# A change to a kernel

A Trainium2 kernel in Tile for eight cores. Each change is traced through the code before it is run; then its result is given, and at the end why.

## The inputs

From the reference program:

~~~python
D_MODEL = 1024
BATCH = 1
SEQ = 1024
DEPTH = 1
CHUNK = 64
Q_BLOCK = 128
HEAD_DIM = 64
MIX_WIDTH = D_MODEL
A_WIDTH = MIX_WIDTH // 2
B_WIDTH = MIX_WIDTH - A_WIDTH
A_HEADS = A_WIDTH // HEAD_DIM
B_HEADS = B_WIDTH // HEAD_DIM
KV_LATENT = 128
IDX_HEADS = 4
IDX_DIM = 32
TOPK_MAX = 256
NUM_BUCKETS = 32
MAX_DISTANCE = 128
ROPE_BASE = 10000.0
RMS_EPS = 1e-6
GN_EPS = 1e-5
FFN_HIDDEN = ((-(-(8 * D_MODEL) // 3) + 255) // 256) * 256
IN_SIZES = [A_WIDTH, KV_LATENT, IDX_HEADS * IDX_DIM, IDX_DIM, IDX_HEADS,
            B_WIDTH, B_WIDTH, B_WIDTH, B_WIDTH]
IN_WIDTH = sum(IN_SIZES)
IN_OFFSETS = [int(o) for o in np.cumsum(IN_SIZES)[:-1]]
kernel_name = "hybrid_dsa_retention_chunk_causal"
_drawn_inputs = setup_float32
def setup_float32(seed: int = 0) -> dict:
    key = jax.random.key(0)
    ks = jax.random.split(key, 20)
    f32 = jnp.float32
    def nrm(k, shape, fan_in):
        return jax.random.normal(k, shape, f32) * fan_in ** -0.5
    def gain(k, shape):
        return 1.0 + 0.02 * jax.random.normal(k, shape, f32)
    return {
        "x": jax.random.normal(ks[0], (BATCH, SEQ, D_MODEL), f32),
        "norm1_w": gain(ks[1], (DEPTH, D_MODEL)),
        "w_in": nrm(ks[2], (DEPTH, D_MODEL, IN_WIDTH), D_MODEL),
        "q_norm_w": gain(ks[3], (DEPTH, HEAD_DIM)),
        "k_norm_w": gain(ks[4], (DEPTH, HEAD_DIM)),
        "kv_norm_w": gain(ks[5], (DEPTH, KV_LATENT)),
        "w_uk": nrm(ks[6], (DEPTH, KV_LATENT, HEAD_DIM), KV_LATENT),
        "w_uv": nrm(ks[7], (DEPTH, KV_LATENT, HEAD_DIM), KV_LATENT),
        "rel_bias": 0.1 * jax.random.normal(ks[8], (NUM_BUCKETS, A_HEADS), f32),
        "ret_gn_w": gain(ks[9], (DEPTH, B_WIDTH)),
        "ret_gn_b": 0.02 * jax.random.normal(ks[10], (DEPTH, B_WIDTH), f32),
        "w_out": nrm(ks[11], (DEPTH, MIX_WIDTH, D_MODEL), MIX_WIDTH),
        "norm2_w": gain(ks[12], (DEPTH, D_MODEL)),
        "w_gate": nrm(ks[13], (DEPTH, D_MODEL, FFN_HIDDEN), D_MODEL),
        "w_up": nrm(ks[14], (DEPTH, D_MODEL, FFN_HIDDEN), D_MODEL),
        "w_down": nrm(ks[15], (DEPTH, FFN_HIDDEN, D_MODEL), FFN_HIDDEN),
    }
def setup_float32(seed=0):
    import zlib
    import numpy as np
    out = dict(_drawn_inputs(seed))
    spreads = {}
    factors = {'q_norm_w': 8.0,
     'k_norm_w': 8.0,
     'kv_norm_w': 8.0,
     'rel_bias': 8.0,
     'ret_gn_w': 31.586,
     'ret_gn_b': 29.857,
     'norm2_w': 13.065}
    for name, (base, spread) in spreads.items():
        noise = np.random.default_rng([zlib.crc32(name.encode()), seed]).standard_normal(out[name].shape)
        drawn = base * np.exp(spread * noise) if base else spread * noise
        out[name] = __import__('jax').numpy.asarray(drawn.astype(out[name].dtype))
    for name, factor in factors.items():
        out[name] = (out[name] * factor).astype(out[name].dtype)
    return out
def setup_inputs():
    return {k: jnp.asarray(v).astype(jnp.bfloat16) for k, v in setup_float32(0).items()}
~~~

## The kernel

This version passes the check below. Parts that the changes do not touch are left out, as marked.

~~~python
import numpy as np
import ml_dtypes
import concourse.bass as bass
import concourse.tile as tile
from concourse import mybir
from concourse.libnrt import PhysicalAddress, get_dma_mask_from_physical, logical_to_physical_core_id
A = mybir.AluOpType
F = mybir.ActivationFunctionType
AX = mybir.AxisListType
f32 = mybir.dt.float32
bf16 = mybir.dt.bfloat16
RG = [list(range(8))]
EPS = 1e-6
GN_EPS = 1e-5
NEG = -1.0e30
BAD = -1.0e9
RAMP = 0.9e-24
NPASS = 9
NF = 2816
def input_shard_spec():
    return {"x": (None, ("core_a", "core_b", "hbm"), None)}
def _tables():
    p = np.arange(128)
    lg = np.log1p(-(2.0 ** (-5.0 - np.arange(8))))
    t = np.arange(1024)
# ... lines 26 to 46 left out
    for r in range(8):
        base[r] = -c[None] * RAMP
        base[r][:, c < (7 - r) * 128] = BAD
        base[r][:64, 960:] = BAD
    ident = np.eye(128)
    i = np.arange(128)
    D = np.zeros((128, 8, 128))
    for h in range(8):
        D[:, h] = np.where(i[None] >= p[:, None], np.exp((i[None] - p[:, None]).clip(0) * lg[h]), 0) / 8.0
    QD = np.zeros((128, 4, 128))
    for pr in range(4):
        QD[:, pr] = np.exp((i[None] + 1) * lg[2 * pr + p // 64][:, None])
    cb = np.concatenate([ident, ident[::-1], D.reshape(128, -1), QD.reshape(128, -1), np.kron(np.eye(2), np.eye(64) - 1 / 64)], 1).astype(ml_dtypes.bfloat16)
    rel = np.arange(383) - 255
    nn = np.abs(rel)
# ... lines 62 to 68 left out
    oh[:, 384:384 + 383] = oh[:, 382::-1]
    return per, base.reshape(1024, 1024), cb, oh.astype(ml_dtypes.bfloat16)
def _route(logical, phys, node):
    rank = logical % 8
    on = [logical_to_physical_core_id(logical - rank + r, node, trn_type="TRN2") for r in range(8)]
    assert on[rank] == phys
    masks = [get_dma_mask_from_physical(p, on[0]) for p in on]
    return rank, PhysicalAddress.from_phys(on[0], node_id=node), masks[rank], sum(bin(m).count("1") for m in masks[1:])
def kernel(tc, ins, outs):
    nc = tc.nc
    V, S, G, T, SP = nc.vector, nc.scalar, nc.gpsimd, nc.tensor, nc.sync
# ... lines 80 to 84 left out
    tb_d = nc.dram_tensor("t_bias", [8, 768], bf16, kind="Internal")
# ... lines 86 to 90 left out
    def bvec(name, n):
        ap = ins[name]
        return bass.AP(ap.tensor if hasattr(ap, "tensor") else ap, 0, [[0, 128], [1, n]])
    def dep(a, b, sync=True):
        tc.add_manual_dep(
            a.ins, b.ins.name,
            mybir.DependencyInfo(
                mybir.DependencyClass.Sync if sync else mybir.DependencyClass.NoSync,
                mybir.DependencyReason.DATA), reason="order")
    with tc.sbuf_pool(name="wbig", bufs=1) as WP, tc.sbuf_pool(name="per", bufs=1) as P, \
            tc.sbuf_pool(name="wk", bufs=2) as K, tc.psum_pool(name="ps", bufs=1) as PS:
        def pa(name):
            return PS.tile([128, 1024], f32, name=name, tag="A", bufs=2)
        def pb(name, shape, dt=f32):
            return PS.tile(shape, dt, name=name, tag="B", bufs=2)
        def pr_(name, shape, dt=f32):
            return PS.tile(shape, dt, name=name, tag="R", bufs=2)
        NT = [(0, 512), (512, 1024), (1024, 1536), (1536, 2048), (2048, 2560), (2560, 2816)]
        U0 = 45632
        O0 = U0 + 45056
        WIN = WP.tile([128, 8, 2852], bf16, name="WIN", offset=0)
        WOUT = WP.tile([128, 8, 1024], bf16, name="WOUT", offset=O0)
        WU = [WP.tile([128, 8, b - a], bf16, name="WU%d" % i, offset=U0 + i * 8192) for i, (a, b) in enumerate(NT)]
        WG = [WP.tile([128, 8, b - a], bf16, name="WG%d" % i, offset=i * 8192) for i, (a, b) in enumerate(NT)]
        WDA = [WP.tile([128, 16, 256], bf16, name="WDA%d" % c, offset=(c // 2) * 8192 + (U0 if c % 2 else 0)) for c in range(4)]
        WDB = [WP.tile([128, 6, 256], bf16, name="WDB%d" % c, offset=16384 + (c % 2) * 3072 + (U0 if c // 2 else 0)) for c in range(4)]
        LB = WP.tile([128, 8, 1024], bf16, name="LB", offset=U0 + 24576)
        PC = [(0, 256), (256, 512), (512, 768), (768, 1024)]
        EVO = [WP.tile([128, 8, b - a], bf16, name="EVO%d" % i, offset=O0 + a * 16) for i, (a, b) in enumerate(PC)]
        with tc.manual_schedule(engines={mybir.EngineType.PE, mybir.EngineType.Activation, mybir.EngineType.DVE, mybir.EngineType.Pool}):
            def rsq(out, in0, add, tmp, n=1):
                V.tensor_scalar(out=tmp, in0=in0, scalar1=add, scalar2=None, op0=A.add)
                G.tensor_tensor(out=out, in0=tmp, in1=mh[:, 0:n], op=A.pow)
            last = [None]
            def ld(out, in_, gate=None):
                d = SP.dma_start(out=out, in_=in_)
                if last[0] is not None:
                    dep(d, last[0], False)
                if gate is not None:
                    dep(d, gate)
                last[0] = d
                return d
            def ldw(src, a, b, gate=None):
                return ld(WIN[:, :, a:b], src[:, :, a:b], gate)
            x = P.tile([128, 1024], bf16, name="x")
            ld(x[:], ins["x"][0])
            cb = P.tile([128, 1920], bf16, name="cb")
            cbi = P.tile([128, 128], bf16, name="cbi")
            S.dma_start(out=cbi[:], in_=cb_d[:, 0:128])
            vec = P.tile([8, 128], bf16, name="vec")
            vec2 = P.tile([9, 128], bf16, name="vec2")
            ld(vec[0:8, :], ins["norm1_w"][0].rearrange("(k p) -> k p", p=128))
            S.dma_start(out=vec2[0:8, :], in_=ins["norm2_w"][0].rearrange("(k p) -> k p", p=128))
            S.dma_start(out=vec2[8:9, :], in_=ins["kv_norm_w"][0:1, :])
            wz = K.tile([128, 512], bf16, name="wz", tag="pe")
            V.memset(wz[:], 0.0)
            mh = P.tile([128, 8], f32, name="mh")
            V.memset(mh[:], -0.5)
            act0 = P.tile([128, 1], f32, name="act0")
            S.activation(out=act0[:], in_=mh[:, 0:1], func=F.Exp)
            ldw(w_in, 512, 804)
            wkv = P.tile([128, 128], bf16, name="wkv")
            ld(wkv[:, 0:64], ins["w_uk"][0])
            ld(wkv[:, 64:128], ins["w_uv"][0])
            pid_sp = SP.partition_id()
            per = P.tile([128, 144], f32, name="per")
            ld(per[:], per_d[bass.ds(pid_sp * 128, 128), :])
            base = K.tile([128, 1024], f32, name="base", tag="sc")
            ld(base[:], base_d[bass.ds(pid_sp * 128, 128), :])
            ldw(w_in, 0, 512)
            knw = P.tile([128, 64], bf16, name="knw")
            ld(knw[:], bvec("k_norm_w", 64))
            rb = P.tile([32, 8], bf16, name="rb")
            ld(rb[:], ins["rel_bias"][:, :])
            oh = K.tile([32, 768], bf16, name="oh", tag="zf2")
            ld(oh[:], oh_d[:, :])
            qnw = P.tile([128, 64], bf16, name="qnw")
            ld(qnw[:], bvec("q_norm_w", 64))
            ld(WIN[:, 0:2, 1316:1828], w_in[:, 0:2, 1316:1828])
            ident = cbi[:]
            flip = cb[:, 128:256]
            Dt = cb[:, 256:1280]
            QDt = cb[:, 1280:1792]
            Ct = cb[:, 1792:1920]
            EVIK = P.tile([96, 15, 128], bf16, name="EVIK", tag="evik")
            EVK = P.tile([128, 15, 194], bf16, name="EVK", tag="evk")
            EVU = P.tile([128, 8, 256], bf16, name="EVU", tag="evu")
            ones = P.tile([128, 128], bf16, name="ones")
# ... lines 179 to 182 left out
            skv = P.tile([128, 194], bf16, name="skv")
            kaug = P.tile([128, 128], bf16, name="kaug")
            qaug = P.tile([128, 8, 128], bf16, name="qaug")
# ... lines 186 to 191 left out
            pid0 = P.tile([128, 1], f32, name="pid0")
            V.tensor_copy(out=pid0[:], in_=mh[:, bass.ds(pid_v, 1)])
            tt = P.tile([128, 2 * NPASS + 2], f32, name="tt")
            ab = P.tile([128, 2 * NPASS + 2], f32, name="ab")
            pm2 = P.tile([128, 2 * NPASS], f32, name="pm2")
            for k in range(NPASS):
                w = 2.0 ** -(k + 2)
                V.memset(pm2[:, 2 * k:2 * k + 1], w if k < NPASS - 1 else 2 * w)
                V.memset(pm2[:, 2 * k + 1:2 * k + 2], -w if k < NPASS - 1 else 0.0)
            pwz = pr_("pwz", [128, 512])
            for i in range(8):
                T.matmul(pwz[:], lhsT=wz[:, 0:128], rhs=wz[:], start=True, stop=True)
            junk = K.tile([128, 1024], bf16, name="junk", tag="junk", bufs=1)
            st = P.tile([128, 64], f32, name="st")
            S.activation(out=junk[:], in_=x[:], func=F.Square, scale=1.0 / 32, accum_out=st[:, 0:1])
            rstd = st[:, 1:2]
            epsv = st[:, 2:3]
            rsq(rstd, st[:, 0:1], EPS, st[:, 12:13])
            V.tensor_scalar(out=epsv, in0=st[:, 0:1], scalar1=EPS, scalar2=EPS, op0=A.add, op1=A.mult)
            pvec = pr_("pvec", [128, 8], bf16)
            T.transpose(pvec[:], vec[:], ident[0:8, 0:8])
            nv = P.tile([128, 8], f32, name="nv")
            V.tensor_copy(out=nv[:], in_=pvec[:])
            pxt = [pb("pxt%d" % c, [128, 4, 128], bf16) for c in range(2)]
            for k in range(8):
                T.transpose(pxt[k // 4][:, k % 4, :], x[:, k * 128:(k + 1) * 128], ident)
            for i in range(5):
                T.matmul(pwz[:], lhsT=wz[:, 0:128], rhs=wz[:], start=True, stop=True)
            hi = [P.tile([128, 2, 128], bf16, name="hi%d" % k) for k in range(4)]
            lo = [P.tile([128, 2, 128], bf16, name="lo%d" % k) for k in range(4)]
            xtfs = [K.tile([128, 2, 128], f32, name="xtf%d" % k, tag=("rt1", "rt2")[k % 2]) for k in range(4)]
            def x_scale(k):
                V.tensor_tensor(out=xtfs[k][:], in0=pxt[k // 2][:, 2 * (k % 2):2 * (k % 2) + 2, :],
                                in1=nv[:, 2 * k:2 * k + 2].unsqueeze(2).to_broadcast([128, 2, 128]), op=A.mult)
                S.copy(out=hi[k][:], in_=xtfs[k][:])
            def x_low(k, e):
                e.tensor_tensor(out=lo[k][:], in0=xtfs[k][:], in1=hi[k][:], op=A.subtract)
# ... lines 229 to 235 left out
            x_low(3, G)
            def xs(k, both=True):
                return ([hi[k // 2][:, k % 2, :], lo[k // 2][:, k % 2, :]] if both else [hi[k // 2][:, k % 2, :]])
            pvec2 = pb("pvec2", [128, 9], bf16)
            T.transpose(pvec2[:], vec2[:], ident[0:9, 0:9])
            nv2 = P.tile([128, 9], f32, name="nv2")
            V.tensor_copy(out=nv2[:], in_=pvec2[:])
            pct = pr_("pct", [128, 128])
            zi = pb("zi", [128, 164])
            for k in range(8):
                for i, src in enumerate(xs(k)):
                    fl = dict(start=(k == 0 and i == 0), stop=(k == 7 and i == 1))
                    T.matmul(pct[:], lhsT=WIN[:, k, 512:640], rhs=src, **fl)
                    T.matmul(zi[:], lhsT=src, rhs=WIN[:, k, 640:804], **fl)
            ikaug = P.tile([128, 96], bf16, name="ikaug")
            S.activation(out=ikaug[:, 0:64].rearrange("p (a b) -> p a b", a=2), in_=zi[:, 128:160].unsqueeze(1).to_broadcast([128, 2, 32]),
                         func=F.Copy, scale=rstd)
            cth = P.tile([128, 2, 128], bf16, name="cth")
            S.activation(out=cth[:, 0, :], in_=pct[:], func=F.Copy, scale=nv2[:, 8:9])
            V.scalar_tensor_tensor(out=ikaug[:, 64:96], in0=zi[:, 128:160], scalar=rstd, in1=ikaug[:, 0:32], op0=A.mult, op1=A.subtract)
            ziq = P.tile([128, 164], f32, name="ziq")
            S.copy(out=ziq[:], in_=zi[:])
            iqaug = P.tile([128, 4, 96], bf16, name="iqaug")
            iqv = ziq[:, 0:128].rearrange("p (h d) -> p h d", h=4)
            S.copy(out=iqaug[:, :, 0:32], in_=iqv)
            S.copy(out=iqaug[:, :, 64:96], in_=iqv)
            V.scalar_tensor_tensor(out=cth[:, 1, :], in0=pct[:], scalar=nv2[:, 8:9], in1=cth[:, 0, :], op0=A.mult, op1=A.subtract)
            csq = P.tile([128, 128], bf16, name="csq")
            S.activation(out=csq[:], in_=pct[:], func=F.Square, scale=128.0 ** -0.5)
            pwf = pa("pwf")
            def warm(n):
                for i in range(n):
                    T.matmul(pwf[:, 0:512], lhsT=wz[:, 0:128], rhs=wz[:], start=True, stop=True)
            warm(3)
            pik = pr_("pik", [96, 128], bf16)
            T.transpose(pik[:], ikaug[:], ident)
            warm(1)
            sik = P.tile([96, 128], bf16, name="sik")
# ... lines 274 to 280 left out
            for h in range(4):
                T.transpose(piq[:, h, :], iqaug[:, h, :], ident)
            pkv = pr_("pkv", [128, 132])
            T.matmul(pkv[:, 128:129], lhsT=csq[:], rhs=ones[:, 0:1], start=True, stop=True)
            T.matmul(pkv[:, 0:128], lhsT=cth[:, 0, :], rhs=wkv[:], start=True, stop=False)
            T.matmul(pkv[:, 0:128], lhsT=cth[:, 1, :], rhs=wkv[:], start=False, stop=True)
            iqT = P.tile([96, 4, 128], bf16, name="iqT", tag="iqT")
            S.copy(out=iqT[:], in_=piq[:])
# ... lines 289 to 291 left out
            rsq(st[:, 5:6], pkv[:, 128:129], epsv, st[:, 13:14])
            def zmm(ps, a, b, both, ks=range(8)):
                for k in ks:
                    l = xs(k, both)
                    for i, src in enumerate(l):
                        T.matmul(ps, lhsT=src, rhs=WIN[:, k, a:b], start=(k == 0 and i == 0), stop=(k == 7 and i == len(l) - 1))
            zq = pr_("zq", [128, 512])[:]
            zmm(zq, 0, 512, True, range(0, 1))
            ikw = P.tile([96, 8, 128], bf16, name="ikw", tag="ikw")
            V.tensor_copy(out=ikw[:], in_=EVIK[:, bass.ds(pid_v, 8), :])
            iw = ziq[:, 160:164]
            iwp = P.tile([128, 8], f32, name="iwp")
            V.tensor_scalar(out=iwp[:, 0:4], in0=iw, scalar1=0.0, scalar2=None, op0=A.max)
            V.tensor_scalar(out=iwp[:, 4:8], in0=iw, scalar1=0.0, scalar2=None, op0=A.min)
            kq = P.tile([128, 64], f32, name="kq")
# ... lines 307 to 310 left out
            sT_ = K.tile([8, 768], bf16, name="sT_", tag="zf2")
            def bias_row(a):
                pt = pb("ptb", [8, 384])
                T.matmul(pt[:], lhsT=rb[:], rhs=oh[:, a:a + 384], start=True, stop=True)
                S.copy(out=sT_[:, a:a + 384], in_=pt[:])
            def mult(e, out, in0, in1):
                e.tensor_tensor(out=out, in0=in0, in1=in1, op=A.mult)
            kw = P.tile([128, 8, 128], bf16, name="kw")
            vw = P.tile([128, 8, 66], bf16, name="vw", tag="vw")
            kwf = kw[:].rearrange("p a b -> p (a b)")
            ikwf = ikw[:].rearrange("p a b -> p (a b)")
            ss = P.tile([128, 64], f32, name="ss")
            qs = P.tile([128, 24], f32, name="qs")
            qs2 = P.tile([128, 8], f32, name="qs2")
            junk2_ = P.tile([128, 256], bf16, name="junk2_")
            rh = P.tile([128, 1], f32, name="rh")
            cos = P.tile([128, 96], f32, name="cos")
# ... lines 328 to 333 left out
            def score_mm(h):
                pd = pa("pd")
                for c in range(2):
                    T.matmul(pd[:, c * 512:(c + 1) * 512], lhsT=iqT[:, h, :], rhs=ikwf[:, c * 512:(c + 1) * 512], start=True, stop=True)
                rl = K.tile([128, 1024], f32, name="rl", tag="f4")
                S.activation(out=rl[:], in_=pd[:], func=F.Relu, accum_out=st[:, 16 + h:17 + h])
                rls.append(rl)
            def score_acc(h):
                s2t = K.tile([128, 1024], f32, name="s2t", tag="sc")
                V.scalar_tensor_tensor(out=s2t[:], in0=rls[h][:], scalar=iw[:, h:h + 1], in1=scs[-1][:], op0=A.mult, op1=A.add)
                scs.append(s2t)
# ... lines 345 to 362 left out
            BQ = P.tile([128, 8, 256], bf16, name="BQ")
            BQl = ld(BQ[:], bass.AP(tb_d[:, :].tensor, 0, [[1, 128], [768, 8], [1, 256]]))
            qbl = ldw(w_in, 804, 1316, vbl)
            gnw = P.tile([128, 512], bf16, name="gnw", tag="gnw")
            ld(gnw[:], bvec("ret_gn_w", 512))
            gnb = P.tile([128, 512], bf16, name="gnb", tag="gnb")
# ... lines 369 to 379 left out
            zqf = K.tile([128, 512], f32, name="zqf", tag="zf")
# ... lines 381 to 383 left out
            def ldc(out, in_):
                prev.append(ld(out, in_, prev[-2]))
# ... lines 386 to 398 left out
            u = K.tile([128, 1024], f32, name="u", tag="f4")
# ... lines 400 to 404 left out
            def warm2(n):
                for i in range(n):
                    T.matmul(pww[:, 0:512], lhsT=wz[:, 0:128], rhs=wz[:], start=True, stop=True)
            zk = pr_("zk", [128, 512])
            zmm(zk[:], 1316, 1828, False)
            zkf = K.tile([128, 512], f32, name="zkf", tag="zk")
            S.copy(out=zkf[:], in_=zk[:])
            zvt = pr_("zvt", [128, 4, 128])
            for j in range(4):
                for k in range(8):
                    T.matmul(zvt[:, j, :], lhsT=WIN[:, k, 1828 + j * 128:1956 + j * 128], rhs=xs(k, False)[0], start=(k == 0), stop=(k == 7))
            q1 = K.tile([128, 8, 64], f32, name="q1", tag="zf")
            mult(G, q1[:], zqf[:].rearrange("p (h d) -> p h d", h=8), qs[:, 16:24].unsqueeze(2).to_broadcast([128, 8, 64]))
            S.copy(out=qaug[:, :, 1:65], in_=q1[:])
            G.tensor_tensor(out=qaug[:, :, 65:128], in0=q1[:, :, 0:63], in1=qaug[:, :, 1:64], op=A.subtract)
            V.scalar_tensor_tensor(out=nmid, in0=mid, scalar=-1.0, in1=invw, op0=A.mult, op1=A.mult)
            sp = K.tile([128, 1024], f32, name="sp", tag="sc")
            V.scalar_tensor_tensor(out=sp[:], in0=u[:], scalar=0.0, in1=sc[:], op0=A.min, op1=A.add)
            V.tensor_scalar(out=nmid1, in0=nmid, scalar1=1.0, scalar2=None, op0=A.add)
            s16 = P.tile([128, 1024], bf16, name="s16", tag="s16")
            V.tensor_scalar(out=s16[:], in0=sp[:], scalar1=invw, scalar2=nmid, op0=A.mult, op1=A.add)
            nsp = K.tile([128, 1024], f32, name="nsp", tag="f4")
            def rot(zsrc, dst, e):
                zz = zsrc.rearrange("p (h t d) -> p h t d", h=8, t=2)
                t1 = K.tile([128, 512], f32, name="t1", tag="zf2")
                t2 = K.tile([128, 512], f32, name="t2", tag="zf2")
                mult(e, t1[:].rearrange("p (a d) -> p a d", d=32), zsrc.rearrange("p (a d) -> p a d", d=32),
                     cos[:, 0:32].unsqueeze(1).to_broadcast([128, 16, 32]))
                mult(e, t2[:].rearrange("p (h t d) -> p h t d", h=8, t=2), zz[:, :, ::-1, :],
                     cos[:, 32:96].rearrange("p (t d) -> p t d", t=2).unsqueeze(1).to_broadcast([128, 8, 2, 32]))
                e.tensor_tensor(out=dst, in0=t1[:], in1=t2[:], op=A.add)
            def raw(h):
                pl = pa("pl")
                for c in range(2):
                    T.matmul(pl[:, c * 512:(c + 1) * 512], lhsT=qT[h][:], rhs=kwf[:, c * 512:(c + 1) * 512], start=True, stop=(c == 0))
                T.matmul(pl[:, 768:1024], lhsT=flip, rhs=BQ[:, h, :], start=False, stop=True)
                S.copy(out=LB[:, h, :], in_=pl[:])
            zvb = P.tile([128, 4, 128], bf16, name="zvb", tag="qdT")
            S.copy(out=zvb[:], in_=zvt[:])
            warm2(6)
            pvr = pr_("pvr", [128, 512])
            for j in range(4):
                T.matmul(pvr[:, j * 128:(j + 1) * 128], lhsT=zvb[:, j, :], rhs=Ct, start=True, stop=True)
            vr = P.tile([128, 512], bf16, name="vr", tag="vr")
            S.activation(out=vr[:], in_=pvr[:], func=F.Copy, scale=rstd)
            qT = [P.tile([128, 128], bf16, name="qT%d" % i, tag="qT%d" % i) for i in range(8)]
            warm2(1)
            pqt = pb("pqt", [128, 8, 128], bf16)
            for h in range(8):
                T.transpose(pqt[:, h, :], qaug[:, h, :], ident)
            warm2(2)
            for i in range(8):
                S.copy(out=qT[i][:], in_=pqt[:, i, :])
            krb = P.tile([128, 512], bf16, name="krb", tag="krb")
            rot(zkf[:], krb[:], G)
            kdec = P.tile([128, 512], bf16, name="kdec", tag="kdec")
# ... lines 461 to 464 left out
            raw(1)
            zqb = pr_("zqb", [128, 512])
            zmm(zqb[:], 804, 1316, False, range(0, 4))
            S.activation(out=nsp[:], in_=sp[:], func=F.Identity, scale=invw, bias=nmid1)
            raw(2)
            zmm(zqb[:], 804, 1316, False, range(4, 8))
            zqbf = K.tile([128, 512], f32, name="zqbf", tag="zk")
            S.copy(out=zqbf[:], in_=zqb[:])
            ob = P.tile([128, 512], bf16, name="ob", tag="ob")
            qrb = P.tile([128, 512], bf16, name="qrb", tag="qrb")
            rot(zqbf[:], qrb[:], G)
            raw(3)
            pu = pr_("pu", [128, 4, 128])
            for pr in range(4):
                T.matmul(pu[:, pr, :], lhsT=kdec[:, pr * 128:(pr + 1) * 128], rhs=vr[:, pr * 128:(pr + 1) * 128], start=True, stop=True)
            su = P.tile([128, 4, 64], bf16, name="su")
            S.copy(out=su[0:64], in_=pu[0:64, :, 0:64])
            S.copy(out=su[64:128], in_=pu[64:128, :, 64:128])
            i2 = cc2.remote_dma_broadcast_einops(EVU[:], su[:].rearrange("p a b -> p (a b)"), remote_sem=cc2.sems[0], repeat="R p f -> S p R f")
            trig2 = cc2.last_trigger
            cc2.wait_inc(cc2.sems[0], i2, acquire=[EVU[:]])
            col2.__exit__(None, None, None)
            raw(4)
            zg = pr_("zg", [128, 512])
            zmm(zg[:], 2340, 2852, False, range(0, 4))
            raw(5)
            raw(6)
            raw(7)
            zmm(zg[:], 2340, 2852, False, range(4, 8))
            for i in (1, 2):
                ld(WU[i][:], w_u[:, :, NT[i][0]:NT[i][1]])
            for i in (0, 1, 2, 3, 4):
                ld(WG[i][:], w_g[:, :, NT[i][0]:NT[i][1]])
            mjunk = P.tile([128, 1024], bf16, name="mjunk", tag="mjunk")
            for k in range(NPASS):
                t = tt[:, k - 1:k] if k else 0.0
                c = st[:, 32 + k:33 + k]
                V.tensor_scalar(out=mjunk[:], in0=s16[:], scalar1=t, scalar2=-255.5, op0=A.is_ge, op1=A.add, accum_out=c)
                if k:
                    pair = ab[:, 2 * k:2 * k + 2]
                    V.tensor_tensor(out=pair, in0=pm2[:, 2 * k:2 * k + 2], in1=t.to_broadcast([128, 2]), op=A.add)
                else:
                    pair = pm2[:, 0:2]
                V.scalar_tensor_tensor(out=tt[:, k:k + 1], in0=c, scalar=pair[:, 0:1], in1=pair[:, 1:2], op0=A.min, op1=A.max)
            cc_ = st[:, 32:32 + NPASS]
            hi_t = tt[:, NPASS - 1:NPASS]
            pen = ss[:, 24:24 + NPASS]
            V.tensor_scalar(out=pen, in0=cc_, scalar1=0.0, scalar2=-2000.0, op0=A.is_ge, op1=A.mult)
            ms = K.tile([128, 1024], f32, name="ms", tag="sc")
            V.scalar_tensor_tensor(out=ms[:], in0=s16[:], scalar=hi_t, in1=nsp[:], op0=A.is_lt, op1=A.mult)
            V.tensor_tensor_reduce(out=ss[:, 36:36 + NPASS], in0=cc_, in1=pen, scale=1.0, scalar=-6.5, op0=A.add, op1=A.max, accum_out=ss[:, 22:23])
            mx8 = P.tile([128, 8], f32, name="mx8")
            V.max(out=mx8[:], in_=ms[:])
            oj = P.tile([128, 8], f32, name="oj")
            V.scalar_tensor_tensor(out=oj[:], in0=per[:, 124:132], scalar=ss[:, 22:23], in1=mx8[:], op0=A.is_equal, op1=A.mult, accum_out=ss[:, 23:24])
            mneg = P.tile([128, 1024], bf16, name="mneg")
            V.tensor_scalar(out=mneg[:], in0=nsp[:], scalar1=ss[:, 23:24], scalar2=NEG, op0=A.is_le, op1=A.mult)
            oa = P.tile([128, 512], bf16, name="oa")
            nmx = P.tile([128, 135], bf16, name="nmx")
            G.memset(nmx[:, 8:135], 0.0)
            gs = P.tile([128, 40], f32, name="gs")
            pes, pos = [], []
            def rowmax(h):
                lj = K.tile([128, 1024], bf16, name="lj", tag="junk", bufs=1)
                V.tensor_tensor_reduce(out=lj[:], in0=LB[:, h, :], in1=mneg[:], scale=1.0, scalar=-3.0e38, op0=A.add, op1=A.max, accum_out=st[:, 48 + h:49 + h])
                V.tensor_scalar(out=nmx[:, 7 - h:8 - h], in0=st[:, 48 + h:49 + h], scalar1=-1.0, scalar2=None, op0=A.mult)
            def rowset(h):
                if h % 4 == 0:
                    pos.append(pb("po", [128, 512]))
                pm = pos[-1][:, 384:512]
                T.matmul(pm, lhsT=nmx[:, 7 - h:135 - h], rhs=ident, start=True, stop=True)
                S.copy(out=qT[h][0:1, :], in_=pm[0:1, :])
            def pov(g):
                return pos[g][:, 0:260].rearrange("p (h d) -> p h d", h=4)
            pps = []
            def lmm(h, then=None, at=3):
                pp = pa("pp")
                for s in range(8):
                    ps = pp[:, s * 128:(s + 1) * 128]
                    T.matmul(ps, lhsT=mneg[:, s * 128:(s + 1) * 128], rhs=ident, start=True, stop=False)
                    if s >= 6:
                        T.matmul(ps, lhsT=BQ[:, h, (s - 6) * 128:(s - 5) * 128], rhs=flip, start=False, stop=False)
                    T.matmul(ps, lhsT=kw[:, s, :], rhs=qT[h][:], start=False, stop=True)
                    if s == at and then is not None:
                        rowset(then)
                pps.append(pp)
            def lexp(h):
                pe = K.tile([128, 8, 128], bf16, name="pe", tag="pe")
                S.activation(out=pe[:].rearrange("p a b -> p (a b)"), in_=pps[h][:], func=F.Exp)
                pes.append(pe)
            def pv(h):
                po = pov(h // 4)
                for s in range(8):
                    T.matmul(po[:, h % 4, :], lhsT=pes[h][:, s, :], rhs=vw[:, s, 0:65], start=(s == 0), stop=(s == 7))
            def norm_o(g, a, b):
                po = pov(g)
                n = b - a
                rc = K.tile([128, 4], f32, name="rc", tag="rc")
                V.reciprocal(out=rc[:, 0:n], in_=po[:, a:b, 64])
                V.tensor_tensor(out=oa[:, g * 256 + a * 64:g * 256 + b * 64].rearrange("p (h d) -> p h d", h=n), in0=po[:, a:b, 0:64],
                                in1=rc[:, 0:n].unsqueeze(2).to_broadcast([128, n, 64]), op=A.mult)
            sttz = P.tile([128, 4, 2, 64], bf16, name="sttz", tag="mjunk")
            G.memset(sttz[:], 0.0)
            swu = P.tile([128, 7, 4, 64], bf16, name="swu", tag="evik")
            mult(G, swu[:], EVU[:, 0:7, :].rearrange("p r (a e) -> p r a e", a=4),
                 per[:, 68:96].rearrange("p (r a) -> p r a", r=7).unsqueeze(3).to_broadcast([128, 7, 4, 64]))
            ST = P.tile([128, 16, 128], bf16, name="ST", tag="evk")
            sTf, sTr = ST[:, 0:8, :], ST[:, 8:16, :]
            prss = []
            def ret_mm(i):
                prs = pr_("prs%d" % i, [128, 4, 128])
                for pr in range(4):
                    sl = slice(64 * i, 64 * i + 64)
                    T.matmul(prs[:, pr, :], lhsT=kqT[sl, pr, :], rhs=kqT[sl, 4 + pr, :], start=True, stop=True)
                prss.append(prs)
            def ret_cp(i):
                S.copy(out=sTf.rearrange("p (a b) c -> p a b c", b=2)[:, :, i, :], in_=prss[i][:])
            def ret_decay(i):
                v = [a.rearrange("p (a b) c -> p a b c", b=2)[:, :, i, :] for a in (sTr, sTf, Dt.rearrange("p (a c) -> p a c", c=128))]
                mult(G, *v)
            rowmax(0)
            rowmax(1)
            rowmax(2)
            rowmax(3)
            rowmax(4)
            rowmax(5)
            rowmax(6)
            rowmax(7)
            ptk = pb("ptk", [128, 8, 128], bf16)
            for pr in range(4):
                T.transpose(ptk[:, pr, :], krb[:, pr * 128:(pr + 1) * 128], ident)
                T.transpose(ptk[:, 4 + pr, :], qrb[:, pr * 128:(pr + 1) * 128], ident)
            pwe = pa("pwe")[:, 0:512]
            for i in range(2):
                T.matmul(pwe, lhsT=ident, rhs=WOUT[:, 0, 0:512], start=True, stop=True)
            kqT = P.tile([128, 8, 128], bf16, name="kqT", tag="ikw")
            S.copy(out=kqT[:, 0:4, :], in_=ptk[:, 0:4, :])
            rowset(0)
            S.copy(out=kqT[:, 4:8, :], in_=ptk[:, 4:8, :])
            qdT = P.tile([128, 4, 128], bf16, name="qdT", tag="qdT")
            mult(G, qdT[:], kqT[:, 4:8, :], QDt.rearrange("p (a b) -> p a b", a=4))
            lmm(0, 1, 4)
            lexp(0)
            ret_mm(0)
            ret_cp(0)
            ret_decay(0)
            lmm(1, 2)
            lexp(1)
            pv(0)
            ret_mm(1)
            ret_cp(1)
            ret_decay(1)
            th = K.tile([128, 512], f32, name="th", tag="zf2")
            S.activation(out=th[:], in_=zg[:], func=F.Tanh, scale=rh[:])
            lmm(2, 3)
            lexp(2)
            zgh = K.tile([128, 512], f32, name="zgh", tag="zf2")
            S.activation(out=zgh[:], in_=zg[:], func=F.Copy, scale=rh[:])
            sg = K.tile([128, 512], f32, name="sg", tag="zk")
            mult(G, sg[:], th[:], zgh[:])
            sg2 = K.tile([128, 512], f32, name="sg2", tag="zk")
            G.tensor_tensor(out=sg2[:], in0=sg[:], in1=zgh[:], op=A.add)
            pv(1)
            pst = pr_("pst", [128, 256])
            for r in range(7):
                T.matmul(pst[:], lhsT=ident, rhs=swu[:, r, :, :].rearrange("p a e -> p (a e)"), start=(r == 0), stop=(r == 6))
            for i in range(2):
                sl = slice(64 * i, 64 * i + 64)
                S.copy(out=sttz[sl, :, i, :], in_=pst[sl, :].rearrange("p (a e) -> p a e", a=4))
            lmm(3, 4)
            lexp(3)
            pv(2)
            ysq = K.tile([128, 8, 64], f32, name="ysq", tag="zf")
            pys = pr_("py", [128, 8, 64])
            for pr in range(4):
                T.matmul(pys[:, 2 * pr:2 * pr + 2, :], lhsT=qdT[:, pr, :], rhs=sttz[:, pr, :, :], start=True, stop=False)
                for hh in (2 * pr, 2 * pr + 1):
                    T.matmul(pys[:, hh, :], lhsT=sTr[:, hh, :], rhs=vr[:, hh * 64:(hh + 1) * 64], start=False, stop=(hh % 2 == 1))
            S.activation(out=ysq[:], in_=pys[:], func=F.Square, scale=0.125)
            V.tensor_reduce(out=gs[:, 16:24], in_=ysq[:], axis=AX.X, op=A.add)
            sgw = K.tile([128, 512], f32, name="sgw", tag="zf2")
            mult(G, sgw[:], sg2[:], gnw[:])
            rsq(gs[:, 32:40], gs[:, 16:24], GN_EPS, gs[:, 24:32], 8)
            sgb = K.tile([128, 512], f32, name="sgb", tag="zf2")
            mult(G, sgb[:], sg2[:], gnb[:])
            pv(3)
            norm_o(0, 0, 4)
            lmm(4, 5)
            lexp(4)
            ysg = K.tile([128, 512], f32, name="ysg", tag="zf")
            mult(V, ysg[:], pys[:].rearrange("p a b -> p (a b)"), sgw[:])
            oT = [P.tile([128, 4, 128], bf16, name="oT%d" % c, tag="oT%d" % c) for c in range(2)]
            def o_tr(pt, src, c, k0, n, e):
                for k in range(n):
                    T.transpose(pt[:, k, :], src[:, (k0 + k) * 128:(k0 + k + 1) * 128], ident)
                e(out=oT[c][:, k0:k0 + n, :], in_=pt)
            def pot(name):
                return PS.tile([128, 16, 128], bf16, name=name, tag="A", bufs=2)
            lmm(5, 6)
            lexp(5)
            pv(4)
            o_tr(pr_("pot0", [128, 2, 128], bf16)[:], oa, 0, 0, 2, S.copy)
            y2 = K.tile([128, 512], f32, name="y2", tag="zf")
            mult(V, y2[:].rearrange("p (a b) -> p a b", a=8), ysg[:].rearrange("p (a b) -> p a b", a=8),
                 gs[:, 32:40].unsqueeze(2).to_broadcast([128, 8, 64]))
            V.tensor_tensor(out=ob[:], in0=y2[:], in1=sgb[:], op=A.add)
            lmm(6, 7)
            lexp(6)
            pv(5)
            norm_o(1, 0, 2)
            px = [pb("px0", [128, 512]), pr_("px1", [128, 512])]
            def pxm(c, kk, last=False):
                for k in kk:
                    T.matmul(px[c][:], lhsT=oT[k // 4][:, k % 4, :], rhs=WOUT[:, k, c * 512:(c + 1) * 512],
                             start=False, stop=(last and k == kk[-1]))
            for c in range(2):
                T.matmul(px[c][:], lhsT=ident, rhs=x[:, c * 512:(c + 1) * 512], start=True, stop=False)
                pxm(c, (0, 1))
            pt = pot("pot1")
            for k in range(4):
                T.transpose(pt[:, k, :], ob[:, k * 128:(k + 1) * 128], ident)
            T.transpose(pt[:, 8, :], oa[:, 256:384], ident)
            V.tensor_copy(out=oT[1][:], in_=pt[:, 0:4, :])
            V.tensor_copy(out=oT[0][:, 2, :], in_=pt[:, 8, :])
            lmm(7)
            lexp(7)
            pv(6)
            pxm(0, (4, 5, 6, 7, 2))
            pv(7)
            norm_o(1, 2, 4)
            pxm(1, (4, 5, 6))
            o_tr(pot("pot2")[:, 0:1, :], oa, 0, 3, 1, V.tensor_copy)
            pxm(1, (7, 2))
            pxm(0, (3,), True)
            pxm(1, (3,), True)
            for i in (3, 4):
                ld(WU[i][:], w_u[:, :, NT[i][0]:NT[i][1]])
            ld(WG[5][:], w_g[:, :, NT[5][0]:NT[5][1]])
            ld(WU[5][:], w_u[:, :, NT[5][0]:NT[5][1]])
            x2 = K.tile([128, 1024], f32, name="x2", tag="sc")
            x2b = P.tile([128, 1024], bf16, name="x2b", tag="s16")
            hT = [P.tile([128, 4, 128], bf16, name="hT%d" % c, tag=("gnb", "vw")[c]) for c in range(2)]
            px2 = [PS.tile([128, 2, 128], bf16, name="px2%d" % q, tag="ABAR"[q], bufs=2) for q in range(4)]
            for q in range(4):
                (V.tensor_copy if q >= 2 else S.copy)(out=x2b[:, q * 256:(q + 1) * 256], in_=px[q // 2][:, (q % 2) * 256:(q % 2 + 1) * 256])
            for q in (0, 2, 1, 3):
                for k in (2 * q, 2 * q + 1):
                    T.transpose(px2[q][:, k % 2, :], x2b[:, k * 128:(k + 1) * 128], ident)
                if q >= 2:
                    V.tensor_tensor(out=hT[1][:, 2 * q - 4:2 * q - 2, :], in0=px2[q][:],
                                    in1=nv2[:, 2 * q:2 * q + 2].unsqueeze(2).to_broadcast([128, 2, 128]), op=A.mult)
                else:
                    for k in (2 * q, 2 * q + 1):
                        S.activation(out=hT[0][:, k, :], in_=px2[q][:, k % 2, :], func=F.Copy, scale=nv2[:, k:k + 1])
            junk2 = K.tile([128, 1024], bf16, name="junk2", tag="junk", bufs=1)
            S.activation(out=junk2[:], in_=x2b[:], func=F.Square, scale=1.0 / 32, accum_out=st[:, 9:10])
            rstd2 = st[:, 11:12]
            rsq(rstd2, st[:, 9:10], EPS, st[:, 15:16])
            for c in range(2):
                S.copy(out=x2[:, c * 512:(c + 1) * 512], in_=px[c][:])
            aT = [P.tile([128, 4, 128], bf16, name="aT%d" % i, tag=("krb", "kdec", "vr", "qdT", "iqT", "gnw")[i]) for i in range(6)]
            for i, (a, b) in enumerate(NT):
                n = b - a
                nb = n // 128
                pg, pup = (PS.tile([128, 4, 128], f32, name=nm, tag=tg if i else "A", bufs=2) for nm, tg in (("pg", "B"), ("pup", "R")))
                for ps, w in ((pg, WG), (pup, WU)):
                    for j in range(nb):
                        for k in range(8):
                            T.matmul(ps[:, j, :], lhsT=w[i][:, k, j * 128:(j + 1) * 128], rhs=hT[k // 4][:, k % 4, :], start=(k == 0), stop=(k == 7))
                if i == 0:
                    dg = K.tile([128, 2, 128], bf16, name="dg", tag="rt1")
                    V.tensor_scalar(out=dg[:, 0, :], in0=ident, scalar1=rstd2, scalar2=None, op0=A.mult)
                    V.scalar_tensor_tensor(out=dg[:, 1, :], in0=ident, scalar=rstd2, in1=dg[:, 0, :], op0=A.mult, op1=A.subtract)
                    pR = PS.tile([128, 128], f32, name="pR", tag="B", bufs=2)
                    for j in range(2):
                        T.matmul(pR[:], lhsT=ones[:], rhs=dg[:, j, :], start=(j == 0), stop=(j == 1))
                    R = P.tile([128, 128], f32, name="R")
                    V.tensor_copy(out=R[:], in_=pR[:])
                Rb = R[:].unsqueeze(1).to_broadcast([128, nb, 128])
                g1 = K.tile([128, 4, 128], f32, name="g1", tag="zf")
                V.tensor_tensor(out=g1[:, 0:nb, :], in0=pg[:, 0:nb, :], in1=Rb, op=A.mult)
                sl_ = K.tile([128, 4, 128], f32, name="sl_", tag="zf2")
                S.activation(out=sl_[:, 0:nb, :], in_=g1[:, 0:nb, :], func=F.Silu)
                slr = K.tile([128, 4, 128], f32, name="slr", tag="zk")
                G.tensor_tensor(out=slr[:, 0:nb, :], in0=sl_[:, 0:nb, :], in1=Rb, op=A.mult)
# ... lines 750 to 753 left out
            fin = [P.tile([128, b - a], bf16, name="fin%d" % i, tag=("ob", "fin1", "fin2", "fin3")[i]) for i, (a, b) in enumerate(PC)]
            pf = [PS.tile([128, b - a], f32, name="pf%d" % i, tag=("A", "A", "B", "R")[i], bufs=2) for i, (a, b) in enumerate(PC)]
            for i, (a, b) in enumerate(PC):
                for k in range(22):
                    T.matmul(pf[i][:], lhsT=aT[k // 4][:, k % 4, :], rhs=(WDA[i][:, k, :] if k < 16 else WDB[i][:, k - 16, :]), start=(k == 0), stop=(k == 21))
                V.tensor_tensor(out=fin[i][:], in0=pf[i][:], in1=x2[:, a:b], op=A.add)
            ov = outs[0][0].rearrange("(r p) f -> p r f", p=128)
            with tc.collective(replica_groups=RG, shared_outs=[e[:] for e in EVO], sems=len(PC)) as cc:
                for arm in tc.SwitchCoreId([mybir.EngineType.Pool, mybir.EngineType.SP], n=256):
                    rank, dst, mask, total = _route(arm.logical, arm.pa.phys, arm.node_id_4)
                    if rank == 0:
                        cc.wait_entry_barrier(synchronizes=[EVO[0][:]])
# ... lines 766 to 774 left out
~~~

## The check

Each version is built for the chip and then run in the instruction-level simulator with its race detector on. The run must end, and the outputs must be finite and agree with the reference within bounds. A version can fail by a data race, a semaphore race, a deadlock, NaN or inf, wrong values, a read of memory that it has not written, or a refusal by the build. The simulator fills memory that was never written with NaN and refuses most reads of bytes that still belong to an earlier tile. Tile gives a tile its slot at its first write; tiles of one tag take their slots in the order in which the code first writes them, while other ready work may be reordered; a deadlock over slots is found when the kernel is built.

## Change 1, to the kernel above

~~~diff
--- before.py
+++ after.py
@@ -13,6 +13,8 @@
 EPS = 1e-6
 GN_EPS = 1e-5
 NEG = -1.0e30
+BIG = float(ml_dtypes.bfloat16(1.0e30))
+NMM = 4
 BAD = -1.0e9
 RAMP = 0.9e-24
 NPASS = 9
@@ -146,6 +148,8 @@
             V.memset(wz[:], 0.0)
             mh = P.tile([128, 8], f32, name="mh")
             V.memset(mh[:], -0.5)
+            bigc = P.tile([128, 1], f32, name="bigc")
+            V.memset(bigc[:], BIG)
             act0 = P.tile([128, 1], f32, name="act0")
             S.activation(out=act0[:], in_=mh[:, 0:1], func=F.Exp)
             ldw(w_in, 512, 804)
@@ -541,16 +545,21 @@
                 pp = pa("pp")
                 for s in range(8):
                     ps = pp[:, s * 128:(s + 1) * 128]
-                    T.matmul(ps, lhsT=mneg[:, s * 128:(s + 1) * 128], rhs=ident, start=True, stop=False)
+                    mm = h < NMM
+                    if mm:
+                        T.matmul(ps, lhsT=mneg[:, s * 128:(s + 1) * 128], rhs=ident, start=True, stop=False)
                     if s >= 6:
-                        T.matmul(ps, lhsT=BQ[:, h, (s - 6) * 128:(s - 5) * 128], rhs=flip, start=False, stop=False)
-                    T.matmul(ps, lhsT=kw[:, s, :], rhs=qT[h][:], start=False, stop=True)
+                        T.matmul(ps, lhsT=BQ[:, h, (s - 6) * 128:(s - 5) * 128], rhs=flip, start=not mm, stop=False)
+                    T.matmul(ps, lhsT=kw[:, s, :], rhs=qT[h][:], start=not mm and s < 6, stop=True)
                     if s == at and then is not None:
                         rowset(then)
                 pps.append(pp)
             def lexp(h):
                 pe = K.tile([128, 8, 128], bf16, name="pe", tag="pe")
-                S.activation(out=pe[:].rearrange("p a b -> p (a b)"), in_=pps[h][:], func=F.Exp)
+                pef = pe[:].rearrange("p a b -> p (a b)")
+                S.activation(out=pef, in_=pps[h][:], func=F.Exp)
+                if h >= NMM:
+                    V.tensor_tensor(out=pef, in0=pef, in1=mT[:], op=A.min)
                 pes.append(pe)
             def pv(h):
                 po = pov(h // 4)
@@ -594,13 +603,15 @@
             for pr in range(4):
                 T.transpose(ptk[:, pr, :], krb[:, pr * 128:(pr + 1) * 128], ident)
                 T.transpose(ptk[:, 4 + pr, :], qrb[:, pr * 128:(pr + 1) * 128], ident)
-            pwe = pa("pwe")[:, 0:512]
-            for i in range(2):
-                T.matmul(pwe, lhsT=ident, rhs=WOUT[:, 0, 0:512], start=True, stop=True)
+            pmT = PS.tile([128, 8, 128], bf16, name="pmT", tag="A", bufs=2)
+            for k in range(8):
+                T.transpose(pmT[:, k, :], mneg[:, k * 128:(k + 1) * 128], ident)
+            mT = P.tile([128, 1024], bf16, name="mT", tag="s16")
             kqT = P.tile([128, 8, 128], bf16, name="kqT", tag="ikw")
             S.copy(out=kqT[:, 0:4, :], in_=ptk[:, 0:4, :])
             rowset(0)
             S.copy(out=kqT[:, 4:8, :], in_=ptk[:, 4:8, :])
+            S.activation(out=mT[:], in_=pmT[:].rearrange("p a b -> p (a b)"), func=F.Identity, bias=bigc[:])
             qdT = P.tile([128, 4, 128], bf16, name="qdT", tag="qdT")
             mult(G, qdT[:], kqT[:, 4:8, :], QDt.rearrange("p (a b) -> p a b", a=4))
             lmm(0, 1, 4)
@@ -662,32 +673,33 @@
                 return PS.tile([128, 16, 128], bf16, name=name, tag="A", bufs=2)
             lmm(5, 6)
             lexp(5)
+            o_tr(pr_("pot0", [128, 2, 128], bf16)[:], oa, 0, 0, 2, S.copy)
             pv(4)
-            o_tr(pr_("pot0", [128, 2, 128], bf16)[:], oa, 0, 0, 2, S.copy)
             y2 = K.tile([128, 512], f32, name="y2", tag="zf")
             mult(V, y2[:].rearrange("p (a b) -> p a b", a=8), ysg[:].rearrange("p (a b) -> p a b", a=8),
                  gs[:, 32:40].unsqueeze(2).to_broadcast([128, 8, 64]))
             V.tensor_tensor(out=ob[:], in0=y2[:], in1=sgb[:], op=A.add)
-            lmm(6, 7)
-            lexp(6)
-            pv(5)
-            norm_o(1, 0, 2)
             px = [pb("px0", [128, 512]), pr_("px1", [128, 512])]
             def pxm(c, kk, last=False):
                 for k in kk:
                     T.matmul(px[c][:], lhsT=oT[k // 4][:, k % 4, :], rhs=WOUT[:, k, c * 512:(c + 1) * 512],
                              start=False, stop=(last and k == kk[-1]))
+            lmm(6, 7)
             for c in range(2):
                 T.matmul(px[c][:], lhsT=ident, rhs=x[:, c * 512:(c + 1) * 512], start=True, stop=False)
-                pxm(c, (0, 1))
+            pxm(0, (0, 1))
+            lexp(6)
+            pv(5)
+            norm_o(1, 0, 2)
+            lmm(7)
+            lexp(7)
+            pxm(1, (0, 1))
             pt = pot("pot1")
             for k in range(4):
                 T.transpose(pt[:, k, :], ob[:, k * 128:(k + 1) * 128], ident)
             T.transpose(pt[:, 8, :], oa[:, 256:384], ident)
             V.tensor_copy(out=oT[1][:], in_=pt[:, 0:4, :])
             V.tensor_copy(out=oT[0][:, 2, :], in_=pt[:, 8, :])
-            lmm(7)
-            lexp(7)
             pv(6)
             pxm(0, (4, 5, 6, 7, 2))
             pv(7)
@@ -702,7 +714,7 @@
             ld(WG[5][:], w_g[:, :, NT[5][0]:NT[5][1]])
             ld(WU[5][:], w_u[:, :, NT[5][0]:NT[5][1]])
             x2 = K.tile([128, 1024], f32, name="x2", tag="sc")
-            x2b = P.tile([128, 1024], bf16, name="x2b", tag="s16")
+            x2b = P.tile([128, 1024], bf16, name="x2b", tag="mjunk")
             hT = [P.tile([128, 4, 128], bf16, name="hT%d" % c, tag=("gnb", "vw")[c]) for c in range(2)]
             px2 = [PS.tile([128, 2, 128], bf16, name="px2%d" % q, tag="ABAR"[q], bufs=2) for q in range(4)]
             for q in range(4):
~~~

### Trace

**Step 1. Hunks in order.**
- Constants: `BIG` = bf16 rounding of 1e30 as a float, and `NMM = 4`.
- `bigc`: new [128,1] f32 tile in pool P, filled on Vector.
- `lmm`: for h >= 4 the mask matmul is dropped and the start flags move to the next matmul. `lexp`: for h >= 4 a Vector `min` against `mT`, in place on `pe`.
- `pwe` (PSUM tag A) is replaced by `pmT` (tag A, bf16, 2 KiB). `mT` takes tag `s16` and is written on Scalar.
- Tail: `pot0` moves before `pv(4)`; `px` is opened after `lmm(6,7)`; `lmm(7)`, `lexp(7)` and `pxm(1,(0,1))` come before `pot1`.
- `x2b` moves from tag `s16` to tag `mjunk`.

**Step 2. Mask value and orientation.** `mneg` is (nsp <= threshold) * NEG in bf16, so each entry is zero or bf16(-1e30) = -BIG. `T.transpose(pmT[:, k, :], mneg[:, k*128:(k+1)*128], ident)` gives [key, query], bf16 in and out. The scores are `lhsT=kw[:, s, :], rhs=qT[h]`, also [key, query], at column s*128+q. For k = 0, 3 and 7 the flattened column of `pmT` is the same k*128+q. `F.Identity` with `bias=bigc[:]` and unit scale gives 0+BIG = BIG or -BIG+BIG = 0, both exact in fp32 and then in bf16. Were `BIG` plain 1e30, a residue would remain for masked keys; the `ml_dtypes.bfloat16` rounding prevents that. The mask is right.

**Step 3. Start flags.** h = 0: `mm` True, mask matmul start=True, the others `start=False` (`not mm` and `not mm and s < 6` are False), as before. h = 4, s = 0: one matmul, start=True, stop=True. s = 5: the same. s = 6: `BQ` start=True, stop=False, then `kw` start = (True and False) = False, stop=True. s = 7: likewise. Does a start at s = 1 harm s = 0 in the same bank? It clears bits but not data, and group s = 0 is already closed. `rowset(then)` after s = 3 writes the `po` bank, not `pp`. No partial sum is lost.

**Step 4. `pmT` and tag A.** Tag A has two 4 KiB slots. After the `raw` calls `pmT` takes one and `lmm(0)` the other; `lmm(1)` then needs the `pmT` slot or waits for `lexp(0)`. The reader of `pmT` is the `mT` activation, placed on Scalar before `lexp(0)` and needing only transposes issued earlier. Each `pmT` slice is 256 bytes with aligned pairs, the form in which the Trainium skill says a two-byte transpose lands at its own addresses. The removed `pwe` only multiplied `ident` by `WOUT` and nobody read it. Its wait on the `WOUT` load moves to the first `pxm`, which reads the tile itself. No wait is lost.

**Step 5. `mT` in `s16`, `x2b` in `mjunk`.** s16's printed readers are the NPASS counts and `ms`, all on Vector before `mneg` exists, and `pmT` needs `mneg`. So the slot can free before the Scalar write of `mT`. Tag `mjunk`: `mjunk`, then `sttz` (1 KiB), then `x2b` (2 KiB, equal to `mjunk`'s size). `sttz` is last read by the `pys` matmuls, long before `x2b`'s first copy. That move is needed only so that `mT` may live until min(7); it holds.

**Step 6. The `min` operands.** `pef` and `mT` are bf16, 1024 columns, in SBUF, both starting at partition 0: legal for Vector and in one quadrant. `mT` is written before `lexp(4)` on Scalar, and min(4) waits on both. `pv(4)` reads `pes[4]` after the Vector write, a tracked dependency. The name `mT` is bound before `lexp(4)` is called.

**Step 7. Overflow.** Heads 4 to 7 now exponentiate masked logits too. `rowmax` subtracts the maximum over kept keys only (`in1=mneg`). With `q_norm_w` and `k_norm_w` scaled by 8, logits spread by roughly 64, taking the usual 1/8 scale, so an unselected key can exceed the kept maximum by more than 88 in some rows, and `pe` then holds +inf. What follows? min(inf, 0) = 0, not NaN as a multiply would give; kept entries are at most about 1, far below BIG. `pv` reads only the result. So the inf is absorbed before any sum. The stated rule asks for finite outputs; whether a transient inf in `pe` is refused is not stated. This stays a residual risk.

**Step 8. Order of the tail, engine by engine.**
- Tensor: lmm(4), lmm(5), pot0 transposes, pv(4), lmm(6), px opens, pxm(0), pv(5), lmm(7), pxm(1), pot1 transposes, pv(6), and so on.
- Scalar: exp4, rowset(6) copy, exp5, `pot0` copy, rowset(7) copy, exp6, exp7.
- Vector: norm_o(0), min4, ysg, min5, y2, ob, min6, norm_o(1,0,2), min7, the `oT` copies.

pot0's transposes need norm_o(0), which needs pv(3), earlier on Tensor. pv(4) needs min4, which needs exp4. norm_o(1,0,2) needs pv(5), which needs min5, earlier on Vector. min7 needs exp7, which needs lmm(7), placed after pv(5). No edge points backward.

**Step 9. Slots in the tail.** `pe` has two buffers: pe6 needs pv(4) done, and Tensor issues it before lmm(6); pe7 needs pv(5), before lmm(7). Tag A: pp6 reuses pp4 after exp4, pp7 reuses pp5 after exp5, pot1 reuses pp6 after exp6. Tag B: `px0` follows `pos[0]`, whose last reader norm_o(0) is earlier; `pos[1]` holds the other slot. Tag R: `pot0` takes the slot of `pst`, read by Scalar long before; `px1` takes that of `pys` after ysg, or of `pot0` after its copy. ysg needs min4 and the Pool gate product only. All can free.

**Step 10. Accumulation in `po` and `px`.** rowset(7) starts in the `pos[1]` bank after pv(4) closed and before pv(5) opens. `px0` and `px1` stay open across lmm(7), in banks of their own. pxm(0) takes k = 0,1 then 4,5,6,7,2 then 3; pxm(1) takes 0,1 then 4,5,6 then 7,2 then 3: each k once, with `stop` only at 3. Sums are complete.

**Step 11. Weighing.** No race, cycle or wrong index came out. The riskiest access is the unmasked exp of heads 4 to 7; `op=A.min` against an exact 0 closes it for the values. The remaining doubt is a finiteness check on intermediates. Forecast: the version should pass.

Verdict before the run: it passes the check (chance of passing: 68 in 100).

### Result

The version produced NaN or inf.

~~~text
concourse.bass_interp.WorkerFailure: Worker process crashed during simulation: 1 (exit code 1), 4 (exit code 1), 5 (exit code 1), 6 (exit code 1), 7 (exit code 1), 8 (exit code 1)
Worker 1 raised bass_rust.NonfiniteError: dt.float32@pp_968_set:[[1024, 128], [1, 1024]]_acted has 1 nonfinite elements, 0.000762939453125%
(The other workers' errors are in this exception's `raised`, and on stderr.)
~~~

## Trying a fix

Step 7 found it: Worker 1's `pp_968_set` `_acted` is the fp32 `F.Exp` result of an unmasked head, h >= `NMM`; 1 of its 128*1024 elements (0.00076%) overflowed before the `min`. The mask must precede `exp`, with masked entries at -BIG instead of 0.

~~~diff
--- before.py
+++ after.py
@@ -558,7 +558,7 @@
                 pe = K.tile([128, 8, 128], bf16, name="pe", tag="pe")
                 pef = pe[:].rearrange("p a b -> p (a b)")
+                if h >= NMM:
+                    V.tensor_tensor(out=pps[h][:], in0=pps[h][:], in1=mT[:], op=A.min)
                 S.activation(out=pef, in_=pps[h][:], func=F.Exp)
-                if h >= NMM:
-                    V.tensor_tensor(out=pef, in0=pef, in1=mT[:], op=A.min)
                 pes.append(pe)
             def pv(h):
@@ -612,5 +612,5 @@
             rowset(0)
             S.copy(out=kqT[:, 4:8, :], in_=ptk[:, 4:8, :])
-            S.activation(out=mT[:], in_=pmT[:].rearrange("p a b -> p (a b)"), func=F.Identity, bias=bigc[:])
+            S.activation(out=mT[:], in_=pmT[:].rearrange("p a b -> p (a b)"), func=F.Identity, scale=2.0, bias=bigc[:])
             qdT = P.tile([128, 4, 128], bf16, name="qdT", tag="qdT")
             mult(G, qdT[:], kqT[:, 4:8, :], QDt.rearrange("p (a b) -> p a b", a=4))
~~~

`mT` becomes BIG for kept keys and 2*(-BIG)+BIG = -BIG for masked ones, so `exp` sees kept logits or -BIG, which gives 0 as in heads 0 to 3. The `min` has one PSUM input and a 4-byte PSUM output. The new risk is order: each exp of heads 4 to 7 waits for Vector, but min4 needs only `norm_o(0)` and `lmm(4)`, and min7 only earlier work. A fault hidden in the reordered tail remains possible. Chance of passing: 85 in 100.

The patched version passed the check.

The message does not name the head, since every head's tile is called `pp`; the run bears out that the overflow came from exponentiating unmasked logits. The `mT` scale and the moved `min` were tested only together, and the patched version was not run on a chip. The patch cures the fault and keeps the change. It gives up an overlap: exp of heads 4 to 7, and the release of their `pp` slots, now wait for Vector. The mask itself need not precede the exponential: a scalar cap on `pps[h]` before `F.Exp`, with the old `min` kept, would also keep the result finite, but it was not run.

## Why change 1 failed

The deciding rule is the check's "NaN or inf": the message shows a nonfinite activation result refused where it is written, before a later instruction can discard it. `rowmax` takes its maximum over `LB[:, h, :]` plus `mneg`, so it bounds the kept keys only. Before the change the `mneg` matmul put masked logits near -1e30 in every head, where exp gives 0.

On a chip (not run) the failing version's `min` with the exact 0 of `mT` turns inf into 0 before `pv` reads it, so only the checker objects.

The trace in hindsight. Step 7 reached the cause and then dismissed it: "So the inf is absorbed before any sum" and "whether a transient inf in `pe` is refused is not stated". The second overlooked the list of failures in the check, which names "NaN or inf" apart from wrong values and does not limit it to the outputs.

The arithmetic was available before the run. The factors of 8 on `q_norm_w` and `k_norm_w` give the spread near 64 that the step used (the 1/8 scale is not printed), and four heads offer 4 x 131072 = 524288 logits per core. Some unselected keys more than 88.7 above a kept maximum are then to be expected, since the selection is by another score and does not keep the largest logits.

Step 11 repeated the error by letting the later `min` settle the earlier exp. The patched version puts the `min` first. Step 5 calls the move of `x2b` needed for `mT` to live until min(7), which is too strong: `x2b` is copied from `px` only after pv(7), and pv(7) already follows min(7).

To carry over. When a mask is moved from before an exponential to after it, check whether any element exponentiated can exceed the subtracted maximum by more than about 88. In this check an overflow there counts as a failure even if the next instruction discards it.
